# A change to a kernel

A Trainium2 kernel in Tile. Each change is traced through the code before it is run; then its result is given, and at the end why.

## The inputs

From the reference program:

~~~python
D_MODEL = 1024
BATCH = 1
SEQ = 1024
DEPTH = 1
DEC_BATCH = 8
DEC_SEQ = 1
PAST_LEN = 2048
PAGE_SIZE = 128
N_HEADS = 8
HEAD_DIM = 64
KV_HEADS = 2
GROUP = N_HEADS // KV_HEADS
NSA_WIDTH = N_HEADS * HEAD_DIM
KV_WIDTH = KV_HEADS * HEAD_DIM
CMP_BLOCK = 32
SEL_BLOCK = 64
SEL_RATIO = SEL_BLOCK // CMP_BLOCK
TOP_K = 16
WINDOW = 512
Q_BLOCK = 128
N_NSA_BRANCH = 3
POOL_WIDTH = 512
POOL_GROUPS = 4
POOL_GROUP_WIDTH = POOL_WIDTH // POOL_GROUPS
POOL_WINDOWS = (2, 4, 8, 16)
POOL_BUF = 15
MEM_TOKENS = 256
MEM_HEADS = 4
MEM_HEAD_DIM = 128
MEM_WIDTH = MEM_HEADS * MEM_HEAD_DIM
N_BRANCH = 3
D_FF = ((8 * D_MODEL // 3 + 255) // 256) * 256
PROJ_WIDTH = NSA_WIDTH + 6 * KV_WIDTH + N_NSA_BRANCH * N_HEADS + POOL_WIDTH + MEM_WIDTH + N_BRANCH * D_MODEL
EPS = 1e-6
NEG = -1e30
BIG = 1e9
kernel_name = "nsa_pool_memory_hybrid_step"
~~~

The reference program's inputs, by name, type and shape:

~~~text
x_prompt: float32 [1, 1024, 1024]
x_sample: float32 [8, 1, 1024]
mem_prompt: float32 [1, 256, 1024]
cache_nsa_kv: float32 [1, 160, 128, 4, 2, 64]
cache_win_kv: float32 [1, 8, 512, 2, 2, 64]
state_pool: float32 [1, 8, 15, 512]
cache_mem_kv: float32 [1, 8, 256, 2, 4, 128]
page_table: int32 [8, 16]
attn_norm_g: float32 [1, 1024]
w_in: float32 [1, 1024, 5400]
nsa_q_g: float32 [1, 64]
nsa_kc_g: float32 [1, 64]
nsa_ks_g: float32 [1, 64]
nsa_kw_g: float32 [1, 64]
cmp_pe_k: float32 [1, 32, 64]
cmp_pe_v: float32 [1, 32, 64]
cmp_wk: float32 [1, 64, 64]
cmp_wv: float32 [1, 64, 64]
w_pool: float32 [1, 4, 128, 128]
pool_scale: float32 [1, 512]
mem_norm_g: float32 [1, 1024]
w_mem_kv: float32 [1, 1024, 1024]
mem_q_g: float32 [1, 128]
mem_k_g: float32 [1, 128]
w_up_nsa: float32 [1, 512, 1024]
w_up_pool: float32 [1, 512, 1024]
w_up_mem: float32 [1, 512, 1024]
w_out: float32 [1, 1024, 1024]
ffn_norm_g: float32 [1, 1024]
w_gate_up: float32 [1, 1024, 5632]
w_down: float32 [1, 2816, 1024]
~~~

## The kernel

This version passes the check below. Parts that the changes do not touch are left out, as marked.

~~~python
import numpy as np
import concourse.bass as bass
import concourse.tile as tile
from concourse import mybir
F32 = mybir.dt.float32
F32R = mybir.dt.float32r
I32 = mybir.dt.int32
AF = mybir.ActivationFunctionType
ALU = mybir.AluOpType
AX = mybir.AxisListType
PSUM = bass.MemoryType.PSUM
DRAM = bass.MemoryType.DRAM
D = 1024
KD = D // 128
TP = 1024
NB = 8
T = TP + NB
CH = ((0, 344), (344, 344), (688, 344))
CW = max(n for _, n in CH)
NEG = -1e30
EPS = 1e-6
FF = 2816
NFF = FF // 128
SLICES = [(0, 6), (6, 6), (12, 5), (17, 5)]
NPG = 16
PHYS = 160
ACT_LN_EXP = 6
NT, NH, NU, NX = 12, 4, 10, 6
PSB = (1, 3, 3, 1)
UA = 15
BT = 1
MG = 5
PARTS = 2
NB2 = 6
NM = 6
OL = (0, 0, 0, 1) * 2
XG_ADD = (2, 4, 6)
XG_SQ = (1, 3, 5, 7)
SEQ = "M0 M1 u00 M2 u01 P0 u10 i0 M3 u11 P1 o0 u20 i1 u21 P2 o1 u30 i2 P3 u31 l0 o2 i3 o3"
PT = "tg"
EOFF = 12000
GOFF = 6000
G0, G1, GA = 13, 17, 20
UG = (-4, 14, 29)
WINS = (2, 4, 8, 16)
SC = 0.125
SCM = 128 ** -0.5
_CW = {}
# ... lines 49 to 51 left out
    def add(name, a):
        nonlocal off
        a = np.asarray(a, np.float32)
        b = np.zeros((128, a.shape[1]), np.float32)
        b[:a.shape[0]] = a
        parts.append(b)
        _CW[name] = (off, a.shape[1], a.shape[0])
        off += a.shape[1]
# ... lines 60 to 87 left out
def _jlt():
    i = np.arange(30)
    return np.broadcast_to((i[None, :] < i[:, None]).reshape(1, 900), (64, 900)).astype(np.float32)
_GW = dict(attn=(0, 8), ffn=(8, 8), mem=(16, 8), q=(24, 1), kc=(25, 1), ks=(26, 1), kw=(27, 1), mq=(28, 1),
           mk=(29, 1), ps=(30, 4), pek=(34, 32), pev=(66, 32))
def _prep(I):
    f = lambda a: np.ascontiguousarray(np.asarray(a, np.float32))
    g = {k: np.asarray(v) for k, v in I.items()}
    A = {}
# ... lines 97 to 100 left out
    def tiles(cols):
        a = w[:, :, cols]
        n = a.shape[2] // 128
        return a.reshape(KD, 128, n, 128).transpose(2, 1, 0, 3).reshape(n, 128, KD * 128)
    s = lambda a, n: list(range(a, a + n))
    A["w_p"] = f(tiles(s(768, 128) + s(1024, 128) + s(0, 512) + s(512, 256) + s(1304, 512) + s(1816, 512)))
    A["w_m"] = f(tiles(s(2328, 3072)))
# ... lines 108 to 124 left out
    A["w_cmp"] = wkv
    two = lambda a: np.concatenate([a, a], 0)
    cols = [g["attn_norm_g"][0].reshape(8, 128).T, g["ffn_norm_g"][0].reshape(8, 128).T,
            g["mem_norm_g"][0].reshape(8, 128).T]
# ... lines 129 to 149 left out
_OUT = dict(o_y=(8, 128, T), o_k=(4, 128, T), o_v=(T, 256), o_wk=(128, NB * 512), o_wv=(4, 128, NB * 128),
            o_pu=(4, 128, T), o_ps=(128, 4 * NB * 15), o_mk=(4, 128, 256), o_mv=(256, 512))
def _post(R):
    y = R["o_y"].reshape(D, T).T
    k = R["o_k"].reshape(4, 128, T).transpose(2, 0, 1)
    v = R["o_v"]
    nsa = np.stack([k[:, 0], k[:, 1], k[:, 2], v[:, :128]], 1).reshape(T, 4, 2, 64)
    win = np.stack([k[:, 3], v[:, 128:]], 1).reshape(T, 2, 2, 64)
    wk = R["o_wk"].reshape(128, NB, 512).transpose(1, 2, 0)
    wv = R["o_wv"].reshape(512, NB, 128).transpose(1, 0, 2)
    ws = np.stack([wk, wv], 2).reshape(NB, 512, 2, 2, 64)
    ws = np.concatenate([ws[:, 1:], ws[:, :1]], 1)
    pu = R["o_pu"].reshape(512, T).T
    ps = R["o_ps"].reshape(128, 4, NB, 15).transpose(2, 3, 1, 0).reshape(NB, 15, 512)
    mk = R["o_mk"].reshape(512, 256).T
    mkv = np.stack([mk, R["o_mv"]], 1).reshape(256, 2, 4, 128)
    c = np.ascontiguousarray
    return (c(y[None, :TP]), c(y[TP:, None]), c(nsa[None, None, :TP]), c(nsa[None, TP:, None]),
            c(win[None, None, TP - 512:TP]), c(ws[None]), c(pu[None, None, TP - 15:TP]), c(ps[None]),
            c(mkv[None, None]))
def body(nc, tc, xT, memT, w_p, w_m, w_v, w_mk, w_mv, w_up, w_un, w_out, w_gu, w_dn, w_pool, w_cmp, gains, consts, jlt,
         pg_k, pg_v, win_k, win_v, cm_k, cm_v, st_p, pt, ptv, o_y, o_k, o_v, o_wk, o_wv, o_pu, o_ps, o_mk, o_mv):
    from contextlib import ExitStack, nullcontext
    V, S, G, PE, SY = nc.vector, nc.scalar, nc.gpsimd, nc.tensor, nc.sync
    f = lambda a: a.bitcast(F32)
    outer = ExitStack()
    cp = outer.enter_context(tc.tile_pool(name="cst", bufs=1))
    wp = outer.enter_context(tc.tile_pool(name="wts", bufs=2))
    pp = outer.enter_context(tc.tile_pool(name="psm", bufs=1, space=PSUM))
    dp = outer.enter_context(tc.tile_pool(name="drm", bufs=1, space=DRAM))
    xgp = outer.enter_context(tc.tile_pool(name="xg", bufs=16))
    mgp = outer.enter_context(tc.tile_pool(name="mgp", bufs=MG))
    def mg(w, dt=F32):
        return mgp.tile([128, CW], dt, name="mg", tag="mg", bufs=MG)[:, :w]
    def XG(name):
        return xgp.tile([128, T], F32R, name=name, tag="xg", bufs=16)
    od = [dp.tile([128, T], F32, name=f"od{i}") for i in range(12)]
    gd = [dp.tile([128, T], F32, name=f"gd{i}") for i in range(24)]
    qd = [dp.tile([128, T], F32, name=f"qd{i}") for i in range(4)]
    kd = [dp.tile([128, T], F32, name=f"kd{i}") for i in range(2)]
    vd = dp.tile([T, 256], F32, name="vd")
    ad = [dp.tile([128, T], F32, name=f"ad{i}") for i in range(8)]
    x1d = [dp.tile([128, T], F32, name=f"x1d{i}") for i in range(8)]
    gn = cp.tile([128, 98], F32, name="gn")
    G.dma_start(gn, gains)
    ones = cp.tile([128, 128], F32, name="ones")
    V.memset(ones, 1.0)
    epst = cp.tile([128, 1], F32, name="epst")
    V.memset(epst, EPS)
    def gv(n, i=0):
        return gn[:, _GW[n][0] + i:_GW[n][0] + i + 1]
    def psum(tag="s", dt=F32, w=512):
        return pp.tile([128, w], dt, name="ps_" + tag, tag=tag, bufs=dict(zip(('g', 's', 't', 'p'), PSB))[tag])
    def split(src, hi, lo, he=None, le=None):
        (he or S.copy)(hi, src)
        (le or V.tensor_sub)(lo, src, f(hi))
    def wload(src, n, eng=None, le=None, parts=1):
        wr = wp.tile([128, n], F32, name="wr", tag="wr", padded_shape=[128, T])
        (eng or SY).dma_start(wr, src)
        wh = wp.tile([128, n], F32R, name="wh", tag="wh", padded_shape=[128, 1024])
        wl = wp.tile([128, n], F32R, name="wl", tag="wl", padded_shape=[128, 1024])
        for i in range(parts):
            c = slice(n // parts * i, n // parts * (i + 1))
            split(wr[:, c], wh[:, c], wl[:, c], le=le)
        return wh, wl
    def mm3(ps, terms):
        n = 3 * len(terms)
        i = 0
        for ah, al, bh, bl in terms:
            for x, y in ((ah, bh), (ah, bl), (al, bh)):
                PE.matmul(ps, lhsT=x, rhs=y, start=i == 0, stop=i == n - 1)
                i += 1
    gcnt = [0]
    def gemm(wh, wl, ah, al, K, evac, tag="g", chunks=CH):
        for ci, (c0, n) in enumerate(chunks):
            ps = psum(tag[gcnt[0] % len(tag)])[:, :n]
            gcnt[0] += 1
            mm3(ps, [(wh[:, k * 128:k * 128 + 128], wl[:, k * 128:k * 128 + 128], ah[k][:, c0:c0 + n],
                      al[k][:, c0:c0 + n]) for k in range(K)])
            evac(ci, c0, n, ps)
    def rsqrt(tmp, out, ps, n, inv, p=128):
        w = tmp([128, 512], name="rq_w")[:p, :n]
        a = tmp([128, 512], name="rq_a")[:p, :n]
        V.tensor_scalar(w, ps, -0.5 * inv, -0.5 * EPS, op0=ALU.mult, op1=ALU.add)
        S.activation(a, ps, AF.Ln, bias=epst[:p], scale=inv)
        S.activation(out, a, AF.Exp, scale=-0.5)
        S.activation(a, out, AF.Square)
        V.tensor_mul(w, w, a)
        V.scalar_tensor_tensor(out, w, 1.5, out, op0=ALU.add, op1=ALU.mult)
    A = ExitStack()
    ca = A.enter_context(tc.tile_pool(name="cstA", bufs=1))
    CWID = consts.shape[1]
    ct = ca.tile([128, CWID], F32, name="ct")
    G.dma_start(ct, consts)
    def C(n):
        o, w, r = _CW[n]
        return ct[:r, o:o + w]
    ident = C("ident")
    st_ = {}
    st_["tp"] = A.enter_context(tc.tile_pool(name="sA", bufs=1))
    def TT(dt=F32, name="t"):
        return st_["tp"].tile([128, T], dt, name=name, tag="T", bufs=NT)
    def tmp(shape, dt=F32, name="tm", bufs=2):
        n = 1
        for x in shape[1:]:
            n *= x
        if 128 < n <= 512:
            return st_["tp"].tile(shape, dt, name=name, tag="H", bufs=NH)
        return st_["tp"].tile(shape, dt, name=name, tag=name, bufs=bufs)
    def TU(name):
        return st_["tp"].tile([128, 512], F32, name=name, tag="U", bufs=NU)
    def TX(name):
        return st_["tp"].tile([128, 512], F32R, name=name, tag="X", bufs=NX)
    S.add_instruction(mybir.InstLoadActFuncSet(name=nc.get_next_instruction_name(), act_func_set_id=ACT_LN_EXP,
                                               engine=mybir.EngineType.Activation, ins=[], outs=[]))
    xh, xl, xr = [], [], []
    ssq = TT(name="ssq")
    rstd = cp.tile([128, T], F32, name="rstd")
    W01 = []
    ks, kw = TT(name="z"), TT(name="z")
    def xload(k, c):
        (SY, S)[k % 2].dma_start(xr[k][:, c], xT[k][:, c])
    for k in range(KD):
        xr.append(TT(name="xr"))
        xh.append(XG("xh"))
        xl.append(XG("xl"))
    for ci, (c0, n) in enumerate(CH):
        c = slice(c0, c0 + n)
        pss = [psum("st"[ci % 2])[:, :n] for _ in range(2)]
        for k in range(KD):
            xload(k, c)
            if ci == 0 and k < 2:
                W01.append(wload(w_p[k], 1024, parts=2))
            h, l = xh[k][:, c], xl[k][:, c]
            S.activation(h, xr[k][:, c], AF.Copy, scale=gv("attn", k))
            V.scalar_tensor_tensor(l, xr[k][:, c], gv("attn", k), f(h), op0=ALU.mult, op1=ALU.subtract)
            if k == 0:
                S.activation(ssq[:, c], xr[k][:, c], AF.Square)
# ... lines 288 to 300 left out
        ps = psum("p")[:, :n]
        PE.matmul(ps, lhsT=ones, rhs=ssq[:, c], start=True, stop=True)
# ... lines 303 to 305 left out
    def proj(i, src=None, tag="t"):
        wh, wl = wload((w_p if src is None else src)[i], 1024)
        z = TT(name="z")
        gemm(wh, wl, xh, xl, KD, lambda ci, c0, n, ps: V.tensor_mul(z[:, c0:c0 + n], ps, rstd[:, c0:c0 + n]),
             tag)
        return z
    def hnorm(z, blk, inv, g, cols=CH, split_sq=False):
        for c0, n in cols:
            sq = TU("sq")[:, :n]
# ... lines 315 to 328 left out
    blkr = ca.tile([128, 128], F32R, name="blkr")
    onesr = ca.tile([128, 128], F32R, name="onesr")
    V.tensor_copy(blkr, blk64)
    V.tensor_copy(onesr, ones)
    rtok = ca.tile([128, 9], F32, name="rtok")
    ps = psum("g")
# ... lines 335 to 342 left out
    ksn = ca.tile([128, 2, 8], F32, name="ksn")
# ... lines 344 to 348 left out
    qall = ca.tile([128, 64], F32, name="qall")
# ... lines 350 to 357 left out
    gate = ca.tile([128, 9, 24], F32, name="gate")
    vnew = ca.tile([NB, 256], F32, name="vnew")
# ... lines 360 to 372 left out
        ps = psum("t")[:m, :280]
# ... lines 374 to 381 left out
        V.tensor_scalar(a, a, 1.0, None, op0=ALU.add)
# ... lines 383 to 390 left out
    wcm = ca.tile([128, 256], F32, name="wcm")
    SY.dma_start(wcm, w_cmp)
    pem = ca.tile([128, 2], F32, name="pem")
# ... lines 394 to 397 left out
    kcz = ca.tile([128, 2, 64], F32, name="kcz")
    V.memset(kcz, 0.0)
    VcP = ca.tile([128, 1024], F32R, name="vcp")
    V.memset(f(VcP), 0.0)
    mh, ml = [], []
    for i in range(2):
        z = proj(6 + i)
        SY.dma_start(o_k[i], z)
        if i == 0:
# ... lines 407 to 411 left out
            for y in range(2):
                hi, lo = TT(F32R, "mh"), TT(F32R, "ml")
                for k in range(4):
                    V.scalar_tensor_tensor(mv3(mr[y])[:, k, :], mv3(mr[y])[:, k, :], gv("mem", y * 4 + k), mrs,
                                           op0=ALU.mult, op1=ALU.mult)
                split(mr[y][:, :1024], hi[:, :1024], lo[:, :1024])
                for k in range(4):
                    mh.append(mv3(hi)[:, k, :])
                    ml.append(mv3(lo)[:, k, :])
        pl = tmp([128, 32], name="pl")
        V.tensor_reduce(pl, z[:, :TP].rearrange("p (c l) -> p c l", l=32), axis=AX.X, op=ALU.add)
        V.tensor_scalar(pl, pl, 1 / 32, pem[:, i:i + 1], op0=ALU.mult, op1=ALU.add)
        if i == 0:
            ps = psum("s")[:, :32]
            PE.matmul(ps, lhsT=wcm[:, :128], rhs=pl, start=True, stop=True)
            kc = tmp([128, 32], name="kc", bufs=1)
            V.tensor_copy(kc, ps)
            hnorm(kc, blk64, 1 / 64, gv("kc"), [(0, 32)])
            for kv in range(2):
                for o in range(2):
                    V.tensor_copy(kcz[o * 64:o * 64 + 64, kv, o * 32:o * 32 + 32], kc[kv * 64:kv * 64 + 64])
        else:
# ... lines 434 to 437 left out
            for kv in range(2):
                for j in range(4):
                    r = slice(32 * j, 32 * j + 32)
                    o = (kv * 4 + j) * 128
                    S.copy(VcP[r, o:o + 64], ps[r, kv * 64:kv * 64 + 64])
                    V.tensor_sub(VcP[r, o + 64:o + 128], ps[r, kv * 64:kv * 64 + 64], f(VcP[r, o:o + 64]))
    def soft(st, units, scale, P, extra=None, fin=True):
        nu = len(units)
        p = st.shape[0]
        for u, (s, m) in enumerate(units):
            w = s.shape[-1]
            m = C("strip")[:p, 128:128 + w] if m is None else m
            ini = st[:, u - 1:u] if u else (3e38 if extra is None else extra[0])
            V.tensor_tensor_reduce(P[u], s, m, -scale, ini, ALU.add, ALU.min, st[:, u:u + 1])
        nm = st[:, nu - 1:nu]
        for u in range(nu):
            S.activation(P[u], P[u], AF.Exp, bias=nm, scale=-1.0, accum_out=st[:, 6 + u:7 + u])
        if extra is not None:
            S.activation(st[:, 3:4], extra[0], AF.Exp, bias=nm, scale=-1.0)
            V.scalar_tensor_tensor(st[:, 6:7], st[:, 3:4], extra[1], st[:, 6:7], op0=ALU.mult, op1=ALU.add)
        if not fin:
            return
# ... lines 460 to 464 left out
    def gates(j0, j1, after=None, le=None, tags="gp"):
        for j in range(j0, j1):
            with tc.high_priority(-GOFF), (tc.issue_after(after.ins) if after else nullcontext()):
                wh, wl = wload(w_m[j], 1024, G, le, PARTS)
                def ev(ci, c0, n, ps):
                    z = mg(n)
                    with tc.high_priority(EOFF):
                        S.copy(z, ps)
                    S.dma_start(gd[j][:, c0:c0 + n], z)
                gemm(wh, wl, xh, xl, KD, ev, tags)
    mkt = TT(name="mkt")
    mkh, mkl = TT(F32R, "mkh"), TT(F32R, "mkl")
    def mknorm(x):
        c = slice(x * 512, x * 512 + 512)
        hnorm(mkt[:, c], ones, 1 / 128, gv("mk"), [(0, 512)])
        for j in range(2):
            SY.dma_start(o_mk[x * 2 + j], mkt[:, x * 512 + j * 256:x * 512 + j * 256 + 256])
        split(mkt[:, c], mkh[:, c], mkl[:, c])
    for j in range(4):
        wh, wl = wload(w_mk[j], 1024)
        m = mkt[:, j * 256:j * 256 + 256]
        gemm(wh, wl, mh, ml, KD, lambda ci, c0, n, ps: V.tensor_copy(m, ps), "t", [(0, 256)])
        if j == 2:
            mknorm(0)
    mvh, mvl = ([TX("mv") for _ in range(2)] for _ in range(2))
    pst = [psum("s") for _ in range(2)]
    for a in range(4):
        if a == 2:
            mknorm(1)
        wh, wl = wload(w_mv[a], 1024)
        for kk in range(2):
            k = a * 2 + kk
            for t in range(2):
                c = slice(t * 128, t * 128 + 128)
                w = slice(kk * 512, kk * 512 + 512)
                for x, (p, q) in enumerate(((mh, wh), (ml, wh), (mh, wl))):
                    PE.matmul(pst[t], lhsT=p[k][:, c], rhs=q[:, w], start=k == 0 and x == 0, stop=k == 7 and x == 2)
    for t in range(2):
        m = tmp([128, 512], name="mvr")
        S.copy(m, pst[t])
        SY.dma_start(o_mv[t * 128:t * 128 + 128, :], m)
        split(m, mvh[t], mvl[t])
    mst = {}
    def mem_b(h, g, P):
        pv = psum("p")
        for kt in range(2):
            pt_ = psum("t")
            for i in range(4):
                PE.transpose(pt_[:, i * 128:i * 128 + 128], P[i][:, kt * 128:kt * 128 + 128], ident)
            hi, lo = tmp([128, 512], F32R, name="pth"), tmp([128, 512], F32R, name="ptl")
            split(pt_, hi, lo)
            o = h * 128
            for x, (vv, pq) in enumerate(((mvh, hi), (mvh, lo), (mvl, hi))):
                PE.matmul(pv, lhsT=vv[kt][:, o:o + 128], rhs=pq, start=kt == 0 and x == 0, stop=kt == 1 and x == 2)
        osb = tmp([128, 512], name="osb")
        S.copy(osb, pv)
        SY.dma_start(od[4 + h][:, g * 512:g * 512 + 512], osb)
    def mem_last():
        mem_b(*mst.pop("p"))
    def munit(h, g, qh, ql):
        kh, kl = mkh[:, h * 256:h * 256 + 256], mkl[:, h * 256:h * 256 + 256]
        P = [t[:, y * 256:y * 256 + 256] for t in (TU("P"), TU("P")) for y in range(2)]
        for i in range(4):
            c = slice((g * 4 + i) * 128, (g * 4 + i) * 128 + 128)
            ps = psum("s")[:, :256]
            mm3(ps, [(qh[:, c], ql[:, c], kh, kl)])
            st = tmp([128, 8], name="stq", bufs=6)
            soft(st, [(ps, None)], SCM, [P[i]])
            S.activation(P[i], P[i], AF.Copy, scale=st[:, 5:6])
        if mst:
            mem_last()
        mst["p"] = (h, g, P)
    ext = TU("ext").rearrange("p (a b l) -> p a b l", a=4, b=NB)
    SY.dma_start(ext[:, :, :, 0:15], st_p.rearrange("p (a b l) -> p a b l", a=4, l=15))
    wpr = TU("wpr")
    SY.dma_start(wpr, w_pool)
    wph = TX("wph")
    wpl = TX("wpl")
    split(wpr, wph, wpl)
    def pool_in(gi, win, u):
        SY.dma_start(o_pu[gi], u)
        V.tensor_copy(ext[:, gi, :, 15], u[:, TP:T])
        cur = u
        step = 1
        while step < win:
            nx = TT(name="pl_s")
            V.tensor_add(nx[:, step:TP], cur[:, step:TP], cur[:, 0:TP - step])
            V.tensor_copy(nx[:, 0:step], cur[:, 0:step])
            cur = nx
            step *= 2
        d = cur
        h = tmp([128, 32], name="pl")
        V.tensor_mul(h[:, :16], cur[:, :16], C("icnt")[:, gi * 16:gi * 16 + 16])
        V.scalar_tensor_tensor(d[:, :TP], cur[:, :TP], 1.0 / win, u[:, :TP], op0=ALU.mult, op1=ALU.subtract)
        V.tensor_sub(d[:, :16], h[:, :16], u[:, :16])
        V.tensor_reduce(h[:, 16:24], ext[:, gi, :, 16 - win:16], axis=AX.X, op=ALU.add)
        V.scalar_tensor_tensor(d[:, TP:T], h[:, 16:24], 1.0 / win, u[:, TP:T], op0=ALU.mult, op1=ALU.subtract)
        dh, dl = TT(F32R, "pl_dh"), TT(F32R, "pl_dl")
        split(d, dh, dl)
        return dh, dl
    def pool_out(gi, dh, dl):
        py = TT(name="py")
        gemm(wph[:, gi * 128:gi * 128 + 128], wpl[:, gi * 128:gi * 128 + 128], [dh], [dl], 1,
             lambda ci, c0, n, ps: S.activation(py[:, c0:c0 + n], ps, AF.Copy, scale=gv("ps", gi)), "s")
        SY.dma_start(od[gi], py)
    qmall = ca.tile([128, 32], F32, name="qmall")
    qs_, us, ds = [], {}, {}
    tg = [0]
    def memq(h):
        wh, wl = wload(w_p[12 + h], 1024)
        qh, ql = TT(F32R, "qh"), TT(F32R, "ql")
        def ev(ci, c0, n, ps):
            z = TU("z")[:, :n]
            V.tensor_mul(z, ps, rstd[:, c0:c0 + n])
            hnorm(z, ones, 1 / 128, gv("mq"), [(0, n)], True)
            m = min(n, TP - c0)
            split(z[:, :m], qh[:, c0:c0 + m], ql[:, c0:c0 + m])
            if m < n:
                V.tensor_copy(qmall[:, h * 8:h * 8 + 8], z[:, m:])
        gemm(wh, wl, xh, xl, KD, ev, PT)
        qs_.append((qh, ql))
    for w in SEQ.split():
        i = int(w[1])
        if w[0] == "M":
            memq(i)
        elif w[0] == "P":
            us[i] = proj(8 + i, tag=PT)
        elif w[0] == "u":
            munit(i, int(w[2]), *qs_[i])
        elif w[0] == "l":
            mem_last()
        elif w[0] == "i":
            ds[i] = pool_in(i, WINS[i], us[i])
        else:
            pool_out(i, *ds[i])
    SY.dma_start(o_ps.rearrange("p (a b l) -> p a b l", a=4, l=15), ext[:, :, :, 1:16])
    def strided(t, off, dims):
        a = t if isinstance(t, bass.AP) else t[:]
        return bass.AP(tensor=a.tensor, offset=a.offset + off, ap=[a.ap[0]] + dims)
    pts = ca.tile([1, NB * NPG], I32, name="pts")
    SY.dma_start(pts, pt)
    V.tensor_scalar(pts, pts, 0, PHYS - 1, op0=ALU.max, op1=ALU.min)
    ptr = ca.tile([128, NPG], I32, name="ptr")
    SY.dma_start(ptr, ptv)
    V.tensor_scalar(ptr, ptr, 0, PHYS - 1, op0=ALU.max, op1=ALU.min)
    V.tensor_scalar(ptr, ptr, 16.0, C("c16"), op0=ALU.mult, op1=ALU.add)
    pgk = pg_k.rearrange("(n p) c -> n p c", p=128)
    hist = []
    def pages(src, tab, jobs):
        p0 = jobs[0][1]
        with tc.issue_after(hist[-9].ins) if len(hist) >= 9 else nullcontext():
            rs = nc.values_load_multi_w_load_instructions(
                tab[0:1, p0:p0 + len(jobs)], engines=[mybir.EngineType.SP], min_val=0, max_val=PHYS - 1,
                skip_runtime_bounds_check_because="the table is clamped to the pages there are")[1]
        for (dst, _), r in zip(jobs, rs):
            hist.append(SY.dma_start(dst.rearrange("p (o c) -> p o c", o=1),
                                     src[bass.ds(r, 1)].rearrange("n p c -> p n c")))
    def fold(ps, dst, r, w):
        t = tmp([64, 512], name="fold")
        S.copy(t[:r, :w], ps[r:2 * r, :w])
        V.tensor_add(dst, ps[:r, :w], t[:r, :w])
    qhl = tmp([128, 2, 64], F32R, name="q5", bufs=2)
    split(qall, qhl[:, 0], qhl[:, 1])
    qm = TT(F32R, "qm")
    V.memset(f(qm), 0.0)
    V.tensor_copy(strided(qm, 0, [[129, 8], [8, 16]]), strided(f(qhl), 0, [[1, 8], [8, 16]]))
    qmhl = tmp([128, 2, 32], F32R, name="qmhl", bufs=1)
    split(qmall, qmhl[:, 0], qmhl[:, 1])
    qmm = [TT(F32R, "qmm") for _ in range(2)]
    for s in range(2):
# ... lines 635 to 639 left out
    ps = psum("s")
# ... lines 641 to 645 left out
    for g in range(4):
        ps = psum("s")
        for b in range(NB):
            h, l = TX("kph"), TX("kpl")
            kps = [TU("kpg")[:, :384] for _ in range(4)]
            pages(pgk, pts, [(kps[j], b * NPG + g * 4 + j) for j in range(4)])
            for j, kp in enumerate(kps):
                c = slice(j * 128, j * 128 + 128)
                split(kp[:, 256:], h[:, c], l[:, c], le=G.tensor_sub)
                V.tensor_reduce(pk3[:, :, b, g * 16 + j * 4:g * 16 + j * 4 + 4],
                                kp[:, :256].rearrange("p (s c l) -> p s c l", s=2, l=32), axis=AX.X, op=ALU.add)
            for x, kk in enumerate((h, l)):
                PE.matmul(ps, lhsT=qm[:, b * 128:b * 128 + 128], rhs=kk, start=b == 0 and x == 0,
                          stop=b == 7 and x == 1)
# ... lines 660 to 663 left out
    for b in range(NB):
# ... lines 665 to 668 left out
        h, l = TX("wkh"), TX("wkl")
        split(t, h, l, le=G.tensor_sub)
        for x, kk in enumerate((h, l)):
            PE.matmul(psw, lhsT=qm[:, b * 128:b * 128 + 128], rhs=kk, start=b == 0 and x == 0, stop=b == 7 and x == 1)
    psm = psum("t")[:64, :256]
# ... lines 674 to 688 left out
    ps = psum("s")
    PE.matmul(ps, lhsT=wcm[:, :128], rhs=pool2[:, :512], start=True, stop=True)
# ... lines 691 to 693 left out
    ps = psum("s")
# ... lines 695 to 703 left out
    ps = psum("s")
# ... lines 705 to 713 left out
    V.tensor_tensor(v30(c1), vj, vi, op=ALU.is_equal)
    V.tensor_mul(v30(c1), v30(c1), v30(jl))
    V.tensor_tensor(v30(c2), vj, vi, op=ALU.is_gt)
# ... lines 717 to 723 left out
    ps = psum("s")
# ... lines 725 to 729 left out
        ps = psum("s")
# ... lines 731 to 734 left out
    ps = psum("s")
# ... lines 736 to 744 left out
    V.tensor_reduce(sts[:64, 3:4], sts[:64, 0:3], axis=AX.X, op=ALU.max)
    V.tensor_scalar(sts[:64, 4:5], sts[:64, 3:4], -SC, None, op0=ALU.mult)
    V.tensor_copy(sts[64:128, 4:5], sts[:64, 4:5])
    S.activation(Ss[:, :1024], Ss[:, :1024], AF.Exp, bias=sts[:, 4:5], scale=SC, accum_out=sts[:, 5:6])
    S.activation(sts[:64, 7:8], sts[:64, 2:3], AF.Exp, bias=sts[:64, 4:5], scale=SC)
    V.tensor_copy(sts[:64, 6:7], sts[64:128, 5:6])
    V.tensor_reduce(sts[:64, 8:9], sts[:64, 5:8], axis=AX.X, op=ALU.add)
# ... lines 752 to 754 left out
    V.tensor_copy(sts[64:128, 10:11], sts[:64, 10:11])
    V.tensor_scalar(Ss[:, :1024], Ss[:, :1024], sts[:, 10:11], None, op0=ALU.mult)
    pT = [TT(F32R, "pT") for _ in range(2)]
    for x in range(2):
        ps = psum("s")
# ... lines 760 to 762 left out
        for y in range(2):
            src = ps.rearrange("p (t a h b) -> p a t b h", t=4, a=2, h=8)[:, y]
            d = pT[y][:, x * 512:x * 512 + 512].rearrange("p (t b s h) -> p s t b h", t=4, b=8, s=2)
            split(src, d[:, 0], d[:, 1])
    pd = tmp([64, 8], name="pd", bufs=1)
    V.tensor_scalar(pd, C("e8")[:64], sts[:64, 7:8], sts[:64, 10:11], op0=ALU.mult, op1=ALU.mult)
    ps = psum("s")
    PE.transpose(ps[:8, :64], pd, ident[:64, :64])
# ... lines 771 to 775 left out
    soft(stw, [(Sw, None)], SC, [Sw])
    V.tensor_scalar(Sw, Sw, stw[:, 5:6], g3[:, 2:3], op0=ALU.mult, op1=ALU.mult)
    ps = psum("s")
    for j in range(4):
        PE.transpose(ps[:, j * 64:j * 64 + 64], Sw[:, j * 128:j * 128 + 128], ident[:64, :64])
    pTw = tmp([128, 512], F32R, name="pTw")
    for j in range(4):
        src = ps[:, j * 64:j * 64 + 64].rearrange("p (h b) -> p b h", h=8)
        d = pTw[:, j * 128:j * 128 + 128].rearrange("p (b s h) -> p s b h", b=8, s=2)
        split(src, d[:, 0], d[:, 1])
    Sm = tmp([32, 256], name="Sm")
    fold(psm, Sm, 32, 256)
    stm = tmp([32, 16], name="stm", bufs=1)
    soft(stm, [(Sm, None)], SCM, [Sm])
    V.tensor_scalar(Sm, Sm, stm[:, 5:6], None, op0=ALU.mult)
    ps = psum("s")
    for j in range(2):
        PE.transpose(ps[:, j * 32:j * 32 + 32], Sm[:, j * 128:j * 128 + 128], ident[:32, :32])
    pTm = tmp([128, 2, 2, 32], F32R, name="q5", bufs=2)
    split(ps[:, :64].rearrange("p (k r) -> p k r", k=2), pTm[:, :, 0, :], pTm[:, :, 1, :])
    ptm = TT(F32R, "ptm")
    V.memset(f(ptm), 0.0)
# ... lines 798 to 801 left out
    def weigh(bp, first, w, v):
        PE.matmul(pv2[bp // 2][:, (bp % 2) * 256:(bp % 2) * 256 + 256], lhsT=w, rhs=v, start=first, stop=False,
                  skip_group_check=True)
    for kt in range(4):
        for x in range(2):
            v = TU("wvt")
            c = slice(x * 512, x * 512 + 512)
            SY.dma_start(v, win_v[kt][:, c])
            if kt == 0:
                SY.dma_start(v[0:1].rearrange("p (b d) -> p b d", b=4), vnew[x * 4:x * 4 + 4, 128:256])
            SY.dma_start(o_wv[kt][:, c], v)
            hi, lo = TX("wvth"), TX("wvtl")
            split(v, hi, lo)
            for y in range(2):
                bp = x * 2 + y
                for vv in (hi, lo):
                    weigh(bp, kt == 0 and y == 0 and vv is hi, pTw[:, kt * 128 + bp * 32:kt * 128 + bp * 32 + 32],
                          vv[:, y * 256:y * 256 + 256])
    pso = psum("s")[:64]
    cnt = 0
    for k in range(2):
        for b in range(NB):
            t = TU("cmv")
            SY.dma_start(t, cm_v[k, b // 2][:, (b % 2) * 512:(b % 2) * 512 + 512])
            hi, lo = TX("cmh"), TX("cml")
            split(t, hi, lo, le=None if b % 2 else G.tensor_sub)
            for vv in (hi, lo):
                PE.matmul(pso, lhsT=ptm[:, k * 512 + b * 64:k * 512 + b * 64 + 64], rhs=vv, start=cnt == 0,
                          stop=cnt == 31)
                cnt += 1
    dg = tmp([64, 4, 128], name="dgm")
    V.tensor_mul(dg, pso.rearrange("p (h d) -> p h d", h=4), C("m4")[:64, :, None].to_broadcast([64, 4, 128]))
    om2 = tmp([64, 128], name="q5", bufs=2)
    V.tensor_reduce(om2, dg.rearrange("p h d -> p d h"), axis=AX.X, op=ALU.add)
    om = tmp([32, 128], name="q5", bufs=2)
    fold(om2, om, 32, 128)
    ps = psum("s")
    PE.transpose(ps[:, :32], om, ident[:32, :32])
    omT = tmp([128, 4, 8], name="omT", bufs=1)
    V.tensor_copy(omT, ps[:, :32].rearrange("p (h b) -> p h b", h=4))
    for h in range(4):
        SY.dma_start(od[4 + h][:, TP:T], omT[:, h, :])
    for bp in range(4):
        for half in range(2):
            pr = [[TT(F32R, "vph"), TT(F32R, "vpl")] for _ in range(2)]
            for b in range(2):
                v = TT(name="vpg")[:, :1024]
                g = (bp * 2 + b) * 2 + half
                G.indirect_dma_start(out=v, out_offset=None, in_=pg_v,
                                     in_offset=bass.IndirectOffsetOnAxis(ap=ptr[:, g:g + 1], axis=0))
                for x in range(2):
                    split(v[:, x * 512:x * 512 + 512], *(pr[x][y][:, b * 512:b * 512 + 512] for y in range(2)))
            for t in range(8):
                for vv in pr[t // 4]:
                    weigh(bp, False, pT[half][:, t * 128 + bp * 32:t * 128 + bp * 32 + 32],
                          vv[:, :1024].rearrange("p (b t d) -> p t b d", b=2, t=4)[:, t % 4])
    sv2 = TT(name="sv2")
    for x in range(2):
        S.copy(sv2[:32, x * 512:x * 512 + 512], pv2[x])
    po = psum("s")[:, :64]
    row = lambda b: slice(b, 64, 8)
    PE.matmul(po, lhsT=vnew[:, :128], rhs=pdT, start=True, stop=False, skip_group_check=True)
    for b in range(NB):
        PE.matmul(po[:, row(b)], lhsT=vcs[:64, b * 128:b * 128 + 128], rhs=pcT[:, row(b)], start=False, stop=False,
                  skip_group_check=True)
    for b in range(NB):
        PE.matmul(po[:, row(b)], lhsT=sv2[:32, b * 128:b * 128 + 128], rhs=C("sel")[:32, (b % 2) * 8:(b % 2) * 8 + 8],
                  start=False, stop=b == NB - 1, skip_group_check=True)
    osum = tmp([128, 64], name="pc", bufs=1)
    V.tensor_copy(osum, po)
    for h in range(8):
        a = (h // 4) * 64
        SY.dma_start(od[8 + h // 2][(h % 2) * 64:(h % 2) * 64 + 64, TP:T], osum[a:a + 64, h * 8:h * 8 + 8])
    gates(G0, G1)
    pvs = {}
    def att_a(u, i):
# ... lines 878 to 890 left out
        for a, n in un:
            ps = psum("s")[:, :n]
            for x, kk in enumerate((hh, ll)):
                PE.matmul(ps, lhsT=u["q"][:, i * 128:i * 128 + 128], rhs=kk[:, k0 * 128 + a:k0 * 128 + a + n],
                          start=x == 0, stop=x == 1)
# ... lines 896 to 898 left out
            pd.append(st_["tp"].tile([128, 512], F32, name="P", tag="U", bufs=NU)[:, :w])
# ... lines 900 to 909 left out
        for j in range(BT):
            q = i - BT + 1 + j
            for p_ in u["P"][q][0]:
                lastp[:] = [G.tensor_scalar(p_, p_, st4[:, j, 5:6], gate[:, q, c:c + 1], op0=ALU.mult, op1=ALU.mult)]
    def att_b(u):
        kv, g, br, jj, s = u["kv"], u["g"], u["br"], u["jj"], u["s"]
        if br == 0:
            pvs["pv"] = psum("p")
            pvs["n"] = 0
        pv = pvs["pv"]
        def pvmm(lh, rhs, c0, n, last=False):
            PE.matmul(pv[:, c0:c0 + n], lhsT=lh, rhs=rhs, start=pvs["n"] == 0, stop=last, skip_group_check=True)
            pvs["n"] += 1
        if br == 0:
# ... lines 924 to 927 left out
        for kt in kts:
            qs = [i for i in u["P"] if u["P"][i][2] <= kt <= i]
            pt_ = psum("t")
            n = len(qs) * 128
            for x, i in enumerate(qs):
                pd, offs, k0 = u["P"][i]
                o = (kt - k0) * 128
# ... lines 935 to 940 left out
            if n == 128:
                o = 128 if c0 else 0
                for t in (hi, lo):
                    G.memset(f(t)[:, 128 - o:256 - o], 0.0)
            split(pt_[:, :n], hi[:, o:o + n], lo[:, o:o + n])
            c0 -= o
            n = max(n, 256)
            hl = [hi[:, :n], lo[:, :n]]
            for x in range(2):
                pvmm(u["cs"]["v"][u["br"]][:, kt * 128:kt * 128 + 128], hl[x], c0, n, last=last and x == 1)
# ... lines 951 to 962 left out
    def prep_k(st, kv, br):
        z = TT(name="kz")
        SY.dma_start(z[:64, :TP], kd[br][kv * 64:kv * 64 + 64, :TP])
        hh, ll = TT(F32R, "khh"), TT(F32R, "kll")
        for o in range(2):
            S.copy(hh[o * 64:o * 64 + 64, :TP], z[:64, :TP])
        for o in range(2):
            V.tensor_sub(ll[o * 64:o * 64 + 64, :TP], z[:64, :TP], f(hh[:64, :TP]))
        st["k"][br] = (hh, ll)
    def prep_q(st, kv):
        for j in range(2):
            q = TT(name="qz")
            SY.dma_start(q, qd[kv * 2 + j])
            st["q"].append(q)
    def prep_qs(st, pr):
        r = []
        for s in range(2):
            t = TT(F32R, "qst")
            a, b = s * 64, 64 - s * 64
            S.copy(t[a:a + 64, :TP], st["q"][pr][a:a + 64, :TP])
            V.tensor_sub(t[b:b + 64, :TP], st["q"][pr][a:a + 64, :TP], f(t[a:a + 64, :TP]))
            r.append(t)
        st["qs"] = r
    def prep_v(st, kv):
        vz = TT(name="vz")
        for br in range(2):
            SY.dma_start(vz[:, br * 512:br * 512 + 512].rearrange("p (k d) -> p k d", k=8),
                         vd[:TP, br * 128 + kv * 64:br * 128 + kv * 64 + 64].rearrange("(k p) d -> p k d", p=128))
            t = TT(F32R, "vst")
            d = t[:, :1024].rearrange("p (k s d) -> p k s d", k=8, s=2)
            split(vz[:, br * 512:br * 512 + 512].rearrange("p (k d) -> p k d", k=8), d[:, :, 0, :], d[:, :, 1, :])
            st["v"].append(t)
    def prep_c(st, kv, i4):
# ... lines 996 to 998 left out
        ps = psum("s")
# ... lines 1000 to 1006 left out
        mm = tmp([128, 128], name="q5", bufs=2)
        msk = lambda n: C(n)[:, i4 * 128:i4 * 128 + 128].rearrange("p (i c) -> p i c", i=4)[:, :, None, :] \
            .to_broadcast([128, 4, 4, 32])
        V.tensor_add(s4v, ps.rearrange("p (i j c) -> p i j c", i=4, j=4), msk("cadd"))
        V.tensor_reduce(mm[:, 0:16], s4, axis=AX.X, op=ALU.max)
        G.tensor_sub(s4, s4, mm[:, 0:16, None].to_broadcast([128, 16, 32]))
        S.activation(s4, s4, AF.Exp, scale=SC)
        if i4 == 0:
            V.tensor_mul(s4v[:, 0], s4v[:, 0], C("cmul")[:, None, :].to_broadcast([128, 4, 32]))
# ... lines 1016 to 1023 left out
        for i in range(4):
            PE.transpose(pt_[:, i * 128:i * 128 + 128],
                         s4.rearrange("p a c -> p (a c)")[:, i * 128:i * 128 + 128], ident)
        split(pt_, ptc[0][:, i4 * 512:i4 * 512 + 512], ptc[1][:, i4 * 512:i4 * 512 + 512])
    def prep_a(kv):
        st = dict(k={}, q=[], v=[])
        prep_k(st, kv, 0)
        prep_q(st, kv)
        prep_qs(st, 0)
        return st
    oh, ol = [], []
    ORD = (1, 2, 0)
    def oload(ii, new, raw, le):
        for i in ii:
            h, l = new(i)
            oh.append(h)
            ol.append(l)
        for c0, n in CH:
            for i in ii:
                r = raw(n)
                SY.dma_start(r, od[i][:, c0:c0 + n])
                split(r, oh[i][:, c0:c0 + n], ol[i][:, c0:c0 + n], le=le[i % 8])
    def gated(mg, wh, wl, n, x, ci, k0, tag):
        c0, w = CH[ci]
        gt = mg(w)
        SY.dma_start(gt, gd[ORD[x] * 8 + n][:, c0:c0 + w])
        G.tensor_mul(gt, gt, rstd[:, c0:c0 + w])
        S.activation(gt, gt, AF.Tanh, scale=0.5)
        ps = psum(tag)[:, :w]
        mm3(ps, [(wh[:, k * 128:k * 128 + 128], wl[:, k * 128:k * 128 + 128], oh[x * 4 + k - k0][:, c0:c0 + w],
                  ol[x * 4 + k - k0][:, c0:c0 + w]) for k in range(k0, k0 + 4)])
        V.scalar_tensor_tensor(gt, gt, 1.0, ps, op0=ALU.add, op1=ALU.mult)
        return gt
    def merge1(n, tags, le=None):
        wh, wl = wload(w_up[n], 1024, G, le, PARTS)
        for ci, (c0, w) in enumerate(CH):
            a = gated(mg, wh, wl, n, 0, ci, 0, tags[ci % len(tags)])
            b = gated(mg, wh, wl, n, 1, ci, 4, tags[ci % len(tags)])
            V.tensor_add(a, a, b)
            SY.dma_start(ad[n][:, c0:c0 + w], a)
    def merge1f(n, after):
        with tc.high_priority(-GOFF), (tc.issue_after(after.ins) if after else nullcontext()):
            if n == 0:
                oload(range(8), lambda i: (xh[i], xl[i]), mg, [(V, G)[o].tensor_sub for o in OL])
            merge1(n, "g", G.tensor_sub)
    units = [(kv, pr, g, s, br) for kv in range(2) for pr in range(2) for g in range(2) for s in range(2) for br in range(2)]
    ast = {0: prep_a(0)}
    att_prev = None
    lastp, unitp, gnext = [], [], [G1]
    JOBS = [UG[0] + (UG[1] - UG[0]) * i / (24 - G1) for i in range(24 - G1)] + [UG[1] + (UG[2] - UG[1]) * i / NM for i in range(NM)]
    for ui, (kv, pr, g, s, br) in enumerate(units):
        st = ast[kv]
        todo = {}
        if ui % 16 == 0:
            todo = {0: [lambda: prep_v(st, kv)], 1: [lambda: prep_c(st, kv, 0)], 2: [lambda: prep_k(st, kv, 1)],
                    3: [lambda: prep_c(st, kv, 1)]}
        if ui % 16 == 8:
            prep_qs(st, 1)
        if ui == UA:
            ast[1] = prep_a(1)
        if s == 0 and br == 0:
            pair = {}
        u = dict(kv=kv, pr=pr, g=g, s=s, br=br, jj=pr * 2 + s, h=kv * 4 + pr * 2 + s, q=st["qs"][s], k=st["k"].get(br),
                 cs=st, pair=pair, P={})
        steps = att_b(att_prev) if att_prev else iter(())
        unitp.append(lastp[0] if lastp else None)
        while gnext[0] < 24 + NM and len(unitp) >= JOBS[gnext[0] - G1]:
            af = lastp[0] if lastp and gnext[0] >= GA else None
            if gnext[0] < 24:
                gates(gnext[0], gnext[0] + 1, af, G.tensor_sub, "g")
            else:
                merge1f(gnext[0] - 24, af)
            gnext[0] += 1
        for x, i in enumerate(range(4 * g, 4 * g + 4)):
            att_a(u, i)
            for t in todo.get(x, ()):
                t()
            next(steps, None)
        for _ in steps:
            pass
        att_prev = u
    for _ in att_b(att_prev):
        pass
    for n in range(NM, 8):
        merge1(n, "st")
    oload(range(8, 12), lambda i: (TT(F32R, "oh"), TT(F32R, "ol")), lambda w: TU("olr")[:, :w], [None] * 8)
    hh_, hl_ = [], []
    for n in range(8):
        wh, wl = wload(w_un[n], 512)
        th, tl = (XG("mh"), XG("ml"))
        for ci, (c0, w) in enumerate(CH):
            acc = TU("acc")[:, :w]
            SY.dma_start(acc, ad[n][:, c0:c0 + w])
            b = gated(lambda w: TU("gt")[:, :w], wh, wl, n, 2, ci, 0, "st"[ci % 2])
            V.tensor_add(acc, acc, b)
            S.activation(th[:, c0:c0 + w], acc, AF.Copy, scale=0.5)
            V.scalar_tensor_tensor(tl[:, c0:c0 + w], acc, 0.5, f(th[:, c0:c0 + w]), op0=ALU.mult, op1=ALU.subtract)
        hh_.append(th)
        hl_.append(tl)
    A.close()
    B = ExitStack()
    NT2 = 20
    tp = B.enter_context(tc.tile_pool(name="tB", bufs=NT2))
    sp = B.enter_context(tc.tile_pool(name="sB", bufs=2))
    HT = T // 2
    HC = HT // 2
    CH4 = tuple((i * HC, HC) for i in range(4))
    def T2(dt=F32, name="t"):
        return tp.tile([128, T], dt, name=name, tag="T", bufs=NT2)
    def tmp2(w, name):
        return sp.tile([128, HC], F32, name=name, tag="m", bufs=NB2)[:, :w]
    def opsplit(t, src, w):
        split(src, t[:, :w], t[:, w:2 * w])
        return t
    hn = [None] * 8
    ssq2 = rstd
    B11, B21, B22, T1, T2o, T3, T4n = ([None] * 4 for _ in range(7))
    for oi, n in enumerate((0, 4, 1, 5, 2, 6, 3, 7)):
        wh, wl = wload(w_out[n], 1024)
        yt = hn[n] = T2(name="y")
        def ev(ci, c0, w, ps):
            xr = mg(w)
            SY.dma_start(xr, xT[n][:, c0:c0 + w])
            x1 = tmp2(w, name="x1")
            V.tensor_add(x1, ps, xr)
            SY.dma_start(x1d[n][:, c0:c0 + w], x1)
            S.activation(yt[:, c0:c0 + w], x1, AF.Copy, scale=gv("ffn", n))
            if oi == 0:
                S.activation(ssq2[:, c0:c0 + w], x1, AF.Square)
            else:
                S.activation(x1, x1, AF.Square)
                G.tensor_add(ssq2[:, c0:c0 + w], ssq2[:, c0:c0 + w], x1)
        gemm(wh, wl, hh_, hl_, KD, ev, "t", CH4)
        if n < 4:
            B11[n] = opsplit(T2(F32R, "b11"), yt[:, :HT], HT)
        else:
            k = n - 4
            B21[k] = opsplit(T2(F32R, "b21"), yt[:, :HT], HT)
            t = sp.tile([128, HT], F32, name="tL", tag="L", bufs=2)
# ... lines 1163 to 1166 left out
    for c0, w in CH4:
        ps = psum("s")[:, :w]
        PE.matmul(ps, lhsT=ones, rhs=ssq2[:, c0:c0 + w], start=True, stop=True)
        rsqrt(lambda sh, name: tmp2(HC, name="rq"), rstd2[:, c0:c0 + w], ps, w, 1.0 / D)
    cc = [0]
    def combo(src, w=512):
        tag = ("wh", "wl", "wx")[cc[0] % 3]
        cc[0] += 1
        t = (sp if tag == "wx" else wp).tile([128, 1024], F32R, name="cw", tag=tag, bufs=2)
        return opsplit(t, src, w)
    def wcombos(s1, s2):
        r1, r2 = ([wp.tile([128, 1024], F32, name="wr", tag="wr", padded_shape=[128, T]) for _ in range(2)])
# ... lines 1179 to 1181 left out
        tS = lambda: sp.tile([128, 512], F32, name="tS", tag="S", bufs=4)
# ... lines 1183 to 1195 left out
    def product(ps, a, b, first=True):
        for c in range(2):
            i = 0
            for k in range(4):
                for x, y in ((0, 0), (0, 1), (1, 0)):
                    PE.matmul(ps[c], lhsT=a[:, x * 512 + k * 128:x * 512 + k * 128 + 128],
                              rhs=b[k][:, y * HT + c * HC:y * HT + c * HC + HC], start=first and i == 0, stop=i == 11,
                              skip_group_check=True)
                    i += 1
# ... lines 1205 to 1207 left out
        px, py, pq, pr = two("st"), two("st"), two("st"), two("gp")
# ... lines 1209 to 1238 left out
    acd = [dp.tile([128, T], F32, name=f"acd{i}") for i in range(NFF)]
# ... lines 1240 to 1242 left out
    for k in range(4):
        t = sp.tile([128, HT], F32, name="tL", tag="L", bufs=2)
        G.tensor_sub(t, hn[k][:, HT:], hn[k][:, :HT])
        T1[k] = opsplit(XG("t1"), t, HT)
    for k in range(4):
        t = sp.tile([128, HT], F32, name="tL", tag="L", bufs=2)
        G.tensor_sub(t, hn[k + 4][:, HT:], hn[k][:, HT:])
        T3[k] = opsplit(XG("t3"), t, HT)
    for k in range(4):
        t = sp.tile([128, HT], F32, name="tL", tag="L", bufs=2)
# ... lines 1253 to 1271 left out
    for si, (f0, nf) in enumerate(SLICES):
# ... lines 1273 to 1282 left out
        for n in range(8):
            wh, wl = wload(w_dn[n][:, f0 * 128:(f0 + nf) * 128], nf * 128)
            def evd(ci, c0, w, ps):
                y = ya[n][:, c0:c0 + w]
                if si == 0:
                    xr = mg(w)
                    SY.dma_start(xr, x1d[n][:, c0:c0 + w])
                    V.tensor_add(y, ps, xr)
                else:
                    V.tensor_add(y, ps, y)
                if si == len(SLICES) - 1:
                    SY.dma_start(o_y[n][:, c0:c0 + w], y)
# ... lines 1295 to 1297 left out
def kernel(**inputs):
# ... lines 1299 to 1303 left out
    aps = {n: nc.dram_tensor(n, a.shape, mybir.dt.from_np(a.dtype), kind="ExternalInput").ap()
           for n, a in arrays.items()}
    for n, s in _OUT.items():
        aps[n] = nc.dram_tensor(n, s, F32, kind="ExternalOutput").ap()
# ... lines 1308 to 1312 left out
~~~

## The check

Each version is built for the chip and then run in the instruction-level simulator with its race detector on. The run must end, and the outputs must be finite and agree with the reference within bounds. A version can fail by a data race, a semaphore race, a deadlock, NaN or inf, wrong values, a read of memory that it has not written, or a refusal by the build. The simulator fills memory that was never written with NaN and refuses most reads of bytes that still belong to an earlier tile. Tile gives a tile its slot at its first write; tiles of one tag take their slots in the order in which the code first writes them, while other ready work may be reordered; a deadlock over slots is found when the kernel is built. The race detector takes semaphore waits and drains, with what follows from them, as order. Queue order serves between TensorE's matmuls and transposes, except in the row-tile case below; on another engine it does not order a compute instruction's write after an earlier compute instruction's read, whatever the distance. It also counts as data races, when nothing orders them, two engines on one PSUM bank and 32-partition quadrant, reads included; two matmuls from different row tiles of one tiling mode into one bank and quadrant; and two Pool instructions in which different Q7 cores both read or both write the same 16 partitions, the cores being counted from each operand's start partition. A wait on an engine's compute instruction covers its earlier compute instructions. Most reads of SBUF or PSUM bytes last written under another tensor's name are refused, padding included.

## Change 1, to the kernel above

~~~diff
--- before.py
+++ after.py
@@ -183,7 +183,8 @@
         return mgp.tile([128, CW], dt, name="mg", tag="mg", bufs=MG)[:, :w]
     def XG(name):
         return xgp.tile([128, T], F32R, name=name, tag="xg", bufs=16)
-    od = [dp.tile([128, T], F32, name=f"od{i}") for i in range(12)]
+    oparts = [[dp.tile([128, T], F32, name=f"o{x}{i}") for x in "hl"] for i in range(8)]
+    od = {i: dp.tile([128, T], F32, name=f"od{i}") for i in range(8, 12)}
     gd = [dp.tile([128, T], F32, name=f"gd{i}") for i in range(24)]
     qd = [dp.tile([128, T], F32, name=f"qd{i}") for i in range(4)]
     kd = [dp.tile([128, T], F32, name=f"kd{i}") for i in range(2)]
@@ -516,9 +517,10 @@
             o = h * 128
             for x, (vv, pq) in enumerate(((mvh, hi), (mvh, lo), (mvl, hi))):
                 PE.matmul(pv, lhsT=vv[kt][:, o:o + 128], rhs=pq, start=kt == 0 and x == 0, stop=kt == 1 and x == 2)
-        osb = tmp([128, 512], name="osb")
-        S.copy(osb, pv)
-        SY.dma_start(od[4 + h][:, g * 512:g * 512 + 512], osb)
+        oh_, ol_ = (st_["tp"].tile([128, 512], F32R, name="osp", tag="U", bufs=NU) for _ in range(2))
+        split(pv, oh_, ol_)
+        S.dma_start(oparts[4 + h][0][:, g * 512:g * 512 + 512], f(oh_))
+        G.dma_start(oparts[4 + h][1][:, g * 512:g * 512 + 512], f(ol_))
     def mem_last():
         mem_b(*mst.pop("p"))
     def munit(h, g, qh, ql):
@@ -563,10 +565,13 @@
         split(d, dh, dl)
         return dh, dl
     def pool_out(gi, dh, dl):
-        py = TT(name="py")
-        gemm(wph[:, gi * 128:gi * 128 + 128], wpl[:, gi * 128:gi * 128 + 128], [dh], [dl], 1,
-             lambda ci, c0, n, ps: S.activation(py[:, c0:c0 + n], ps, AF.Copy, scale=gv("ps", gi)), "s")
-        SY.dma_start(od[gi], py)
+        def ev(ci, c0, n, ps):
+            h, l = mg(n, F32R), mg(n, F32R)
+            S.activation(h, ps, AF.Copy, scale=gv("ps", gi))
+            V.scalar_tensor_tensor(l, ps, gv("ps", gi), f(h), op0=ALU.mult, op1=ALU.subtract)
+            S.dma_start(oparts[gi][0][:, c0:c0 + n], f(h))
+            G.dma_start(oparts[gi][1][:, c0:c0 + n], f(l))
+        gemm(wph[:, gi * 128:gi * 128 + 128], wpl[:, gi * 128:gi * 128 + 128], [dh], [dl], 1, ev, "s")
     qmall = ca.tile([128, 32], F32, name="qmall")
     qs_, us, ds = [], {}, {}
     tg = [0]
@@ -837,10 +842,11 @@
     fold(om2, om, 32, 128)
     ps = psum("s")
     PE.transpose(ps[:, :32], om, ident[:32, :32])
-    omT = tmp([128, 4, 8], name="omT", bufs=1)
-    V.tensor_copy(omT, ps[:, :32].rearrange("p (h b) -> p h b", h=4))
+    omT = tmp([128, 2, 4, 8], F32R, name="omT", bufs=1)
+    split(ps[:, :32].rearrange("p (h b) -> p h b", h=4), omT[:, 0], omT[:, 1])
     for h in range(4):
-        SY.dma_start(od[4 + h][:, TP:T], omT[:, h, :])
+        for x in range(2):
+            SY.dma_start(oparts[4 + h][x][:, TP:T], f(omT[:, x, h, :]))
     for bp in range(4):
         for half in range(2):
             pr = [[TT(F32R, "vph"), TT(F32R, "vpl")] for _ in range(2)]
@@ -1064,7 +1070,12 @@
     def merge1f(n, after):
         with tc.high_priority(-GOFF), (tc.issue_after(after.ins) if after else nullcontext()):
             if n == 0:
-                oload(range(8), lambda i: (xh[i], xl[i]), mg, [(V, G)[o].tensor_sub for o in OL])
+                oh.extend(xh)
+                ol.extend(xl)
+                for c0, w in CH:
+                    for i in range(8):
+                        for x, t in enumerate((xh[i], xl[i])):
+                            SY.dma_start(f(t[:, c0:c0 + w]), oparts[i][x][:, c0:c0 + w])
             merge1(n, "g", G.tensor_sub)
     units = [(kv, pr, g, s, br) for kv in range(2) for pr in range(2) for g in range(2) for s in range(2) for br in range(2)]
     ast = {0: prep_a(0)}
~~~

### Trace

**Step 1. The hunks.**
- DRAM tiles: `od[0..7]` become `oparts[i][0]` and `oparts[i][1]`, named `oh0`, `ol0` and so on, each [128, 1032] F32. `od` becomes a dict with keys 8 to 11.
- `mem_b`: the F32 tile of tag H becomes two F32R tiles of tag U. PSUM `pv` (tag p, one bank) is read by a copy and a subtraction, and stores go out from S and G.
- `pool_out`: one `TT` tile becomes two `mg` tiles per chunk, with stores from S and G.
- Decode tail: `omT` grows from [128,4,8] to [128,2,4,8] F32R, with eight small stores.
- `merge1f(0)`: load plus split becomes DMAs straight into the F32 views of `xh` and `xl`.

**Step 2. Names and keys.** Does any printed use still reach `od[0..7]`? The decode store uses `od[8 + h // 2]`, h = 0..7, so keys 8 to 11. The late `oload(range(8, 12), ...)` reads `od[8]` to `od[11]`. Lines 951 to 962 of `att_b` are left out and are not judged. The two comprehensions give 16 distinct names. Each tile carries an explicit name, as `od` does. The local `oh_`, `ol_` do not collide with the later lists `oh`, `ol`.

**Step 3. Coverage of the DRAM bytes.** Is every byte that is loaded written first?
- i = 0..3: `SEQ` holds o0, o1, o2, o3, and `CH` gives 0:344, 344:688, 688:1032, on both parts. Columns 1024:1032 come from `d[:, TP:T]`, written in `pool_in`, so the last chunk is whole.
- i = 4..7: `SEQ` holds u00 through u31. The first unit only sets `mst["p"]`; u01 flushes (0,0); u31 flushes (3,0); `l0` flushes (3,1). Columns g*512 to g*512+512 for g = 0, 1 give 0:1024. The tail 1024:1032 comes from the `omT` loop, h = 0..3, x = 0, 1.

The last load, 688:1032 of part 7, spans the g = 1 store and the tail store, both earlier in the code. Tile records both as producers and waits on their completion, which matters because the Trainium skill says DMAs on one queue are not ordered by the queue. Coverage closes.

**Step 4. `mem_b` operands.** `split(pv, oh_, ol_)` is `S.copy(oh_, pv)` and then `V.tensor_sub(ol_, pv, f(oh_))`. Could the two engines meet in the bank? The subtraction reads `oh_`, so it waits for the copy to complete. It has one PSUM input and one SBUF input, within the PSUM page's limit of one. The next `pv`, in the same single slot, waits for both readers. The stores read `f(oh_)` and `f(ol_)`, F32 into F32, so the S-issued DMA casts nothing.

**Step 5. Tag U slots.** NU = 10. Can two more live tiles close a cycle? Before the first flush `ext` is held until the `o_ps` store, and `wpr` goes after its split. u00 takes two for P. M2 comes after u10's predecessor units only in program order, and its `z` and `sq` are short-lived. At u01: `ext`, P of u00 (2), P of u01 (2), `osp` (2) make 7. The `osp` tiles need the transposes of the older P, which do not need `osp`. They are released by their stores, which depend on nothing later. At u31 the same count holds.

One correction to the wording above: in `SEQ` M2 stands between u00 and u01. Its three chunks write `z` and `sq` and release them after the split, while P of u00 and `ext` hold three slots, so seven remain to rotate. No cycle. Tag H loses a user.

**Step 6. `pool_out` and the `mg` slots.** MG = 5, six tiles per call: h0, l0, h1, l1, h2 take five, and l2 waits until one of them, such as h0, is released. h0 is released by the subtraction for l0 and by its S-issued store. Neither needs l2. PSUM tag s has three banks and each is freed by its own two readers.

Are the operands legal? `S.activation(h, ps, AF.Copy, scale=gv("ps", gi))` was the old form with an F32R output, as in the x load. `V.scalar_tensor_tensor(l, ps, gv, f(h), mult, subtract)` has PSUM in0 and SBUF in1, and the pointer scalar from `gn` starts at partition 0 as does `f(h)`. `mg(n, F32R)` matches `def mg(w, dt=F32)`, both dtypes four bytes. The bank is read by S and then by V with a dependency through h, so there is no collision. The G-issued store reads SBUF only.

**Step 7. Values.** Previously the F32 result went to DRAM, returned, and was split. Now hi = round(ps·g) and lo = ps·g − hi, rounded to F32R. The sum is the same to the order of the lo rounding. For the memory heads hi and lo are the same two operations on the same `pv`. Stores and loads copy four-byte words unchanged, so xh again holds rounded words.

**Step 8. `omT`.** `ps[:, :32].rearrange("p (h b) -> p h b", h=4)` is [128,4,8]; `omT[:, 0]` is [128,4,8]. The product of the free dims is 64, so `tmp` uses tag omT, bufs 1, written once. 256 bytes replace 128. `f(omT[:, x, h, :])` is [128,8], matching 1024:1032. S reads the bank, then V after it.

**Step 9. `merge1f(0)`: WAR on `xh`, `xl`.** The gates 0..23 read these with matmuls. `merge1f(0)` runs only when `gnext` reaches 24, after `gates(23, 24)` in code. Tile tracks the tile accesses, so each load of `t[:, c0:c0+w]` waits for the matmuls that read those columns.

`issue_after` only adds edges on `after`'s engine, which is Pool; the loads are on SP and lose no needed order, since the Pool subtraction that had the edge is gone. Could a waiting SP load block a gate weight? Gate and merge weights come through G. Other SP loads are scheduled in an order that satisfies their dependencies, and the loads wait for earlier gates, for the other earlier readers of `xh` and `xl`, and for the stores into `oparts`. These gates store `gd` from S and need `mg` slots that those stores free. The deleted raw `mg` tiles only ease that tag.

**Step 10. Indices.** `oh.extend(xh)` gives oh[0..7]; `gated` uses x*4 + k − k0: 0..3 for x = 0, and 4..7 for x = 1, k0 = 4. The later `oload` appends 8..11, and x = 2 reads 8 + k. Correct. `XG("mh")` takes xh slots only after `merge1(7)` releases them.

**Step 11. F32R operands written through an F32 view.** Matmuls now read `oh[...]` as F32R where the last writer is a DMA into `f(t)`. Would the builder require a rounding producer? The printed code writes F32R tiles through `f()` with memset (`V.memset(f(VcP), 0.0)`, `G.memset(f(t)...)`) and feeds those bytes to matmuls. However, it also copies `ones` into `onesr` rather than viewing it. The Trainium skill does not say that such a check exists. The bytes are rounded already, and the view is of the same tensor, so the name under which they were written stays. This remains the one open point and rests on builder behaviour not shown.

**Step 12. Weighing.** Coverage, slots, PSUM readers and WAR all close. The riskiest new access is the DMA `SY.dma_start(f(t[:, c0:c0 + w]), oparts[i][x][:, c0:c0 + w])`. Its WAR and RAW close through tracking of the same tiles, and its values through the F32R rounding before the store. A refusal over F32R producers is possible but nothing printed establishes it. The forecast is that this version will pass.

Verdict before the run: it passes the check (chance of passing: 66 in 100).

### Result

The version passed the check. It also gave the right result on a Trainium2 chip.

## Why change 1 passed

A near version was refused by the build:

~~~text
ValueError: only gpsimd can initiate dmas that cast (dtypes that differ, or float32r to float32r), but attempted to cast in_=AP(tensor=Tile(name='osp_2641', shape=VecI64([128, 512]), dtype=dt.float32r, base_partition=0, manual_sbuf_range=None, manual_base_name=None, donated_from=None), offset=0, ap=[[512, 128], [1, 512]], const_val=None, runtime_checks=(), dep_tracking_offset=None) to out=AP(tensor=Tile(name='oh4_80', shape=VecI64([128, 1032]), dtype=dt.float32r, base_partition=0, manual_sbuf_range=None, manual_base_name=None, donated_from=None), offset=0, ap=[[1032, 128], [1, 512]], const_val=None, runtime_checks=(), dep_tracking_offset=None)
[cut]
~~~

From that version to this one:

~~~diff
--- before.py
+++ after.py
@@ -184,5 +184,5 @@
     def XG(name):
         return xgp.tile([128, T], F32R, name=name, tag="xg", bufs=16)
-    oparts = [[dp.tile([128, T], F32R, name=f"o{x}{i}") for x in "hl"] for i in range(8)]
+    oparts = [[dp.tile([128, T], F32, name=f"o{x}{i}") for x in "hl"] for i in range(8)]
     od = {i: dp.tile([128, T], F32, name=f"od{i}") for i in range(8, 12)}
     gd = [dp.tile([128, T], F32, name=f"gd{i}") for i in range(24)]
@@ -520,6 +520,6 @@
         oh_, ol_ = (st_["tp"].tile([128, 512], F32R, name="osp", tag="U", bufs=NU) for _ in range(2))
         split(pv, oh_, ol_)
-        S.dma_start(oparts[4 + h][0][:, g * 512:g * 512 + 512], oh_)
-        G.dma_start(oparts[4 + h][1][:, g * 512:g * 512 + 512], ol_)
+        S.dma_start(oparts[4 + h][0][:, g * 512:g * 512 + 512], f(oh_))
+        G.dma_start(oparts[4 + h][1][:, g * 512:g * 512 + 512], f(ol_))
     def mem_last():
         mem_b(*mst.pop("p"))
@@ -570,6 +570,6 @@
             S.activation(h, ps, AF.Copy, scale=gv("ps", gi))
             V.scalar_tensor_tensor(l, ps, gv("ps", gi), f(h), op0=ALU.mult, op1=ALU.subtract)
-            S.dma_start(oparts[gi][0][:, c0:c0 + n], h)
-            G.dma_start(oparts[gi][1][:, c0:c0 + n], l)
+            S.dma_start(oparts[gi][0][:, c0:c0 + n], f(h))
+            G.dma_start(oparts[gi][1][:, c0:c0 + n], f(l))
         gemm(wph[:, gi * 128:gi * 128 + 128], wpl[:, gi * 128:gi * 128 + 128], [dh], [dl], 1, ev, "s")
     qmall = ca.tile([128, 32], F32, name="qmall")
@@ -847,5 +847,5 @@
     for h in range(4):
         for x in range(2):
-            SY.dma_start(oparts[4 + h][x][:, TP:T], omT[:, x, h, :])
+            SY.dma_start(oparts[4 + h][x][:, TP:T], f(omT[:, x, h, :]))
     for bp in range(4):
         for half in range(2):
@@ -1076,5 +1076,5 @@
                     for i in range(8):
                         for x, t in enumerate((xh[i], xl[i])):
-                            SY.dma_start(t[:, c0:c0 + w], oparts[i][x][:, c0:c0 + w])
+                            SY.dma_start(f(t[:, c0:c0 + w]), oparts[i][x][:, c0:c0 + w])
             merge1(n, "g", G.tensor_sub)
     units = [(kv, pr, g, s, br) for kv in range(2) for pr in range(2) for g in range(2) for s in range(2) for br in range(2)]
~~~

The change moves F32R bytes through DRAM from the S and SY queues, so it could most easily break on operand dtype. The message of the near version states the rule: only gpsimd may start a DMA that casts, and float32r to float32r counts as a cast. The Trainium skill agrees in part: casting is SWDGE only, and a float32r source is read as float32, so a float32r destination always casts.

The near version declared `oparts` as F32R and issued `S.dma_start(oparts[4 + h][0][...], oh_)`. The message names that pair, `osp` into `oh4`. Here the DRAM tiles are declared F32 and the SBUF side goes through `f(...)`, so source and destination are both F32. The same view protects the S store of `h`, the SY stores of `omT` and the SY loads into `xh` and `xl`. That those three kinds would also have been refused is likely; the build stopped at the first. Every loaded column is written earlier: 0:1024 by the g = 0 and 1 stores plus 1024:1032 from `omT` for parts 4 to 7, and the three `CH` chunks for parts 0 to 3. The hi/lo rounding happens before the store, so the words return unchanged.

The trace in hindsight. The forecast was right. Step 4 decided it: "F32 into F32, so the S-issued DMA casts nothing". Step 3's coverage and step 6's six tiles over five slots recount correctly.

Step 9's "the Pool subtraction that had the edge is gone" holds only for the subtractions of the removed `oload`. `OL` gave Pool two of eight parts, six subtractions over three chunks; those are gone, but `merge1` inside the same `issue_after` still issues its weight DMA and `G.tensor_sub` on Pool. The conclusion about SP is unaffected.

Step 11 guessed at a builder check on F32R bytes written through a view; the passing build settles that doubt for this version. Step 9 speaks of "gates 0..23", but the printed calls cover only gates 13 to 23; any call for 0 to 12 is in left-out lines. Step 2 set lines 951 to 962 aside openly.

To carry over. When a change stores or reloads F32R tiles by DMA from the sync or scalar queue, check that both sides of each transfer are F32, by declaration or bitcast, since float32r to float32r counts as a cast that only gpsimd may start.
